# A change to a kernel

A Trainium2 kernel in raw Bass. Each change is traced through the code before it is run; then its result is given, and at the end why.

## The inputs

From the reference program:

~~~python
D_MODEL = 1024
BATCH = 1
SEQ = 512
DEPTH = 2
N_MEM = 256
N_MIXERS = 2
N_A = (DEPTH + 1) // 2
N_B = DEPTH // 2
MIX_WIDTH = D_MODEL
MEM_HEADS = 4
MEM_HEAD_DIM = MIX_WIDTH // 4 // MEM_HEADS
MEM_WIDTH = MEM_HEADS * MEM_HEAD_DIM
MIXER_WIDTH = MIX_WIDTH - MEM_WIDTH
GLA_HEADS = 4
GLA_DV = MIXER_WIDTH // GLA_HEADS
GLA_DK = GLA_DV // 2
GLA_HK = GLA_HEADS * GLA_DK
GLA_GATE_RANK = 16
GLA_GATE_TAU = 16.0
GLA_CHUNK = 64
GLA_IN = 2 * GLA_HK + MIXER_WIDTH + GLA_GATE_RANK + MEM_WIDTH + MIX_WIDTH
DIL_GROUPS = ((128, 1), (512, 4), (2048, 16))
DIL_HEADS = 6
DIL_HEAD_DIM = MIXER_WIDTH // DIL_HEADS
DIL_IN = len(DIL_GROUPS) * 3 * MIXER_WIDTH + MEM_WIDTH + MIX_WIDTH
ROPE_THETA = 500000.0
ROPE_DIM = DIL_HEAD_DIM // 4
NORM_EPS = 1e-6
CTX_LEN = 256
GRID_W = 64
HG_WIDTH = D_MODEL // 2
HG_DIM = 128
HG_HEADS = HG_WIDTH // HG_DIM
CHUNK = 64
DA_WIDTH = D_MODEL // 4
DA_HEADS = 4
DA_V = DA_WIDTH // DA_HEADS
DA_QK = DA_V // 2
Q_BLOCK = 128
FT_GROUPS = 4
def setup_inputs(seed=0):
    out = dict(first_inputs(seed))
    for name, value in second_inputs(seed + 1).items():
        if name != "x":
            out[name + "_2"] = value
    return out
def setup_inputs(seed=0):
    import zlib
    import numpy as np
    out = dict(_drawn_inputs(seed))
    spreads = {}
    factors = {'mem_norm_w': 8.0,
     'norm_w': 2.813,
     'b_gate': 2.694,
     'gla_norm_w': 5.505,
     'norm_g_2': 3.02,
     'hg_lb_logits_2': 8.0,
     'hg_onorm_2': 8.0,
     'da_subln_2': 8.0}
    for name, (base, spread) in spreads.items():
        noise = np.random.default_rng([zlib.crc32(name.encode()), seed]).standard_normal(out[name].shape)
        drawn = base * np.exp(spread * noise) if base else spread * noise
        out[name] = __import__('jax').numpy.asarray(drawn.astype(out[name].dtype))
    for name, factor in factors.items():
        out[name] = (out[name] * factor).astype(out[name].dtype)
    return out
~~~

## The kernel

This version passes the check below. Parts that the changes do not touch are left out, as marked.

~~~python
# ... lines 1 to 4 stand in the diff
import concourse.bass as bass
from concourse import mybir
F32 = mybir.dt.float32
F32R = mybir.dt.float32r
BF16 = mybir.dt.bfloat16
U16 = mybir.dt.uint16
ALU = mybir.AluOpType
ACT = mybir.ActivationFunctionType
AX = mybir.AxisListType.X
# ... lines 14 to 38 left out
        lo, hi = CW[name]
# ... lines 40 to 90 left out
        self.steps, self.count = [], Counter()
    def add(self, kind, *key):
        self.count[kind] += 1
        self.steps.append((kind, self.count[kind], key))
        return self.count[kind]
class Ring:
    def __init__(self, *aps):
        self.aps, self.until, self.busy, self.i = list(aps), [() for _ in aps], [False] * len(aps), 0
    def full(self):
        return all(self.busy)
    def take(self):
        assert not self.full()
        while self.busy[self.i % len(self.aps)]:
            self.i += 1
        j = self.i % len(self.aps)
        self.i += 1
        self.busy[j] = True
        return j, self.aps[j], self.until[j]
    def done(self, j, *points):
        self.until[j], self.busy[j] = points, False
# ... lines 111 to 113 left out
    def wait_ge(self, name, value):
        if self.met.get(name, 0) < value:
            self.met[name] = value
            self.o.wait_ge(self.sems(name), value)
    def wait_all(self, points):
        for name, value in points:
            self.wait_ge(name, value)
# ... lines 121 to 124 left out
    def activation(self, out, in_, func, **kw):
        need = ACT_SET.get(func)
        if need is not None and need != self.loaded:
            self.o.preload_act_table_set(need)
            self.loaded = need
        return self.o.activation(out, in_, func, **kw)
def interleave(jobs, width):
    live, jobs = [], list(jobs)
    while live or jobs:
        while jobs and len(live) < width:
            live.append(jobs.pop(0))
        for j in list(live):
            if next(j, "end") == "end":
                live.remove(j)
def together(lead, follow, rate, start=0):
    for _ in range(start):
        next(follow, None)
    due = 0
    for _ in lead:
        due += rate
        while due >= 1:
            due -= 1
            next(follow, None)
    for _ in follow:
        pass
class Chunk:
    def __init__(self, slot, view, ready, until, loads):
        self.slot, self.view, self.ready, self.until, self.loads = slot, view, ready, until, loads
class Proj:
    def __init__(self, out, pairs, need, until, copies, free):
        self.out, self.pairs, self.need, self.until, self.copies, self.free = out, pairs, need, until, copies, free
        self.n, self.done = 0, []
# ... lines 157 to 162 left out
        self.K, self.V, self.nt, self.q, self.dirs, self.v, self.outs, self.b = K, V, nt, q, dirs, v, outs, bufs
        self.pair, self.turn, self.prod, self.out, self.need, self.vneed = pair, turn, prod, out, need, vneed
        self.state, self.q_ready, self.steps, self.lv, self.am, self.slots = {}, {}, [], {}, {}, {}
        self.gate = None
        self.cum, self.kt, self.dec = {}, {}, {}
def build(nc, A, out, dump=None):
    with ExitStack() as ctx:
        made = {}
        def sem(name):
            if name not in made:
                made[name] = ctx.enter_context(nc.semaphore("s_" + name))
            return made[name]
        PS = ctx.enter_context(nc.psum_tensor("PS", [128, 8, 512], F32))[:, :, :]
        top = [-(-nc.sbuf_base // 32) * 32]
        def at(name, offset, cols, dt=F32):
# ... lines 178 to 185 left out
        MISC = sb("MISC", 128)
        STAT = sb("STAT", 64 * 8)
        X = sb("X", 4096)
        XC = sb("XC", 2048)
        HT = sb("HT", 8 * 768)
        WR = sb("WR", 2 * 4096)
        HNB = sb("HNB", 1024)
        EX = sb("EX", 4096)
        AR_AT = top[0]
        ARN = (nc.sbuf_usable_end - AR_AT) // 4
        AR = at("AR", AR_AT, ARN)
        XSP = nc.dram_tensor("x_spill", (128, 6144), F32, kind="Internal").ap()
        class Arena:
            def __init__(self, base=AR, size=ARN, at=0):
                self.at, self.base, self.size = at, base, size
            def get(self, cols):
                assert self.at + cols <= self.size, (self.at, cols, self.size)
                self.at += cols
                return self.base[:, self.at - cols:self.at]
# ... lines 205 to 212 left out
        MX = EX[:, 0:2048].rearrange("p (i n) -> p i n", i=2)
        hk = lambda k: HT3[:, k, :]
        xt = lambda i: X3[:, i, :] if i < 4 else XC3[:, i - 4, :]
        NBG, GNW, SUBC, LB = MISC[0:96, 0:4], MISC[:, 4:7], MISC[:, 7:9], MISC[:, 9:11]
# ... lines 217 to 228 left out
        def stat(base, size, n):
            j = 8 * (base + (n - 1) % size)
            return STAT[:, j:j + 8]
        bank = lambda b: PS[:, b, :]
        def banks(*ids):
            return Ring(*[bank(b) for b in ids])
        def pair(b):
            return PS[:, b:b + 2, :]
        P = Plan()
# ... lines 238 to 260 left out
        def proj(out_, pairs, chunk, need, until, copies, free=()):
# ... lines 262 to 278 left out
        def tok(act_k, i, chunk, c0, n, ring, need, dst, eng, scale=None, free=(), K=8):
# ... lines 280 to 284 left out
        def feat(act_k, lo, hi, chunk, c0, m, ring, need, dst, eng, scale=None, free=(), K=8):
# ... lines 286 to 317 left out
        ar = Arena()
# ... lines 319 to 321 left out
        ar = Arena()
# ... lines 323 to 326 left out
        th = norms([Norm(MX[:, i, :], [HT3], 128 * i, vec("mem_norm"), None, [("mem", 16)]) for i in range(2)])
# ... lines 328 to 383 left out
        def project_out(BRv, nb, tiles, gain, extra, wout, copy_to, need=None, after=None, taken=()):
# ... lines 385 to 422 left out
        def modulation(l, halves, mbank, tbank, halves_until=(), m_until=(), t_until=()):
            hring, mb, tb = Ring(*halves), Ring(bank(mbank)), Ring(bank(tbank))
            hring.until, mb.until, tb.until = [halves_until, halves_until], [m_until], [t_until]
            for c in range(12):
                w = load(A["w_mod_2"][l][:, 512 * c:512 * c + 512], 8, 512)
                jh, half, h_until = hring.take()
                j, m, until = mb.take()
                for p in proj(m[0:2, :], [(CV[:, k, :], w.view[:, k, :]) for k in range(8)], w, [], until,
                              [("d", half, m[0:2, :], None)], h_until):
                    yield
                mb.done(j, *p.done)
                yield
                j, t, until = tb.take()
                n = P.add("mod", l, c, half, t, until, p)
                hring.done(jh, ("mod_t", n))
                tb.done(j, ("mod_d", n))
        ar = Arena(at=first_base)
        BR1 = ar.get(4096).rearrange("p (i n) -> p i n", i=4)
        QM1 = ar.get(1024).rearrange("p (f n) -> p f n", f=2)
        qkf = ar.get(8 * 512).rearrange("p (f n) -> p f n", f=8)
        VG = ar.get(4 * 768).rearrange("p (i n) -> p i n", i=4)
        LGA = ar.get(4 * 512).rearrange("p (f n) -> p f n", f=4)
        at0 = ar.at
        GL = ar.get(512)
        WGU = ar.get(384)
# ... lines 448 to 460 stand in the diff
                jk, kh, kh_until = b["KH"].take()
                jt, kt, kt_until = b["KT"][d].take()
                js, sp, sp_until = b["SP"][d].take()
                jq, qh, qh_until = b["QH"][d].take()
                jd, dec, dec_until = b["DEC"][d].take()
                H.kt[d], H.dec[d] = kt, dec
                H.state[d] = dict(sp=sp[0:K, 0:nt * V].rearrange("p (i n) -> p i n", n=V), until=sp_until, at={})
                H.slots[d] = (jt, js, jq, jd)
                n = P.add("hp1", H, d, kh[0:K, 0:H.nt * 128], kh_until, dec, dec_until, qh[0:K, 0:nt * 128], qh_until)
                H.cum[d] = ("hp_c", n)
                yield
                n = P.add("hp2", H, d, kh[0:K, 0:128 * nt], qh[0:K, 0:128 * nt])
                H.q_ready[d] = (qh, ("hp_p", n))
                yield
                got = []
                for a in range(0, nt, 4):
                    e = min(nt, a + 4)
                    j, bk, until = H.turn.take()
                    m = P.add("hp3", H, d, a, e, kh, kt, bk, until, kt_until, ("hp_m", n))
                    H.turn.done(j, ("hp_v", m))
                    got.append(("hp_v", m))
                    yield
# ... lines 483 to 489 stand in the diff
                some = H.steps[g0:g0 + per]
                j, bk, until = H.turn.take()
                n = P.add("hp4", H, some, bk, until)
                yield
                for s_, (a, d) in enumerate(some):
                    order = H.dirs[d][3]
                    m = P.add("hp5", H, a, d, bk[0:K, V * s_:V * s_ + V], n)
                    H.state[d]["at"][order[a + 1]] = ("hp_u", m)
                    H.state[d]["last"] = ("hp_u", m)
# ... lines 499 to 506 stand in the diff
            for d in range(len(H.dirs)):
                j, xb, until = H.b["X"][d].take()
                n = P.add("hl1", H, i, d, xb, until)
                H.lv[i][d] = dict(j=j, xb=xb, exped=("hl_e", n))
        def levels_weigh(H, at_):
            i = H.outs[at_]
            for d in range(len(H.dirs)):
                n = P.add("hl2", H, i, d, H.lv[i][d])
                H.lv[i][d]["weighed"] = [("hl_p", n), ("hl_q", n)]
        def levels_multiply(H, i):
            for d in range(len(H.dirs)):
                L = H.lv[i][d]
# ... lines 519 to 522 left out
        def levels_reduce(H, i):
            H.am[i] = []
            for d in range(len(H.dirs)):
                if d:
                    yield
                L = H.lv[i][d]
                jm, M, m_until = H.b["M"].take()
# ... lines 530 to 540 left out
        def output_end(H, i, n, j, bk):
            m = P.add("hoe", H, i, bk, n)
# ... lines 543 to 548 stand in the diff
                if at_ + 1 < len(H.outs):
                    levels_begin(H, at_ + 1)
                yield
                late = i
# ... lines 553 to 558 left out
            n, j, bk = output(H, late)
            output_end(H, late, n, j, bk)
# ... lines 561 to 567 stand in the diff
        th = norms([Norm(X3[:, i, :], [HT3], 128 * i, vec("norm"), None, [("x", 16)]) for i in range(4)])
        r = banks(0, 1, 2, 3, 4, 5, 6, 7)
# ... lines 570 to 593 left out
        for h, H in enumerate(glas):
# ... lines 595 to 615 left out
        ar = Arena(at=first_base)
# ... lines 617 to 624 left out
        th = norms([Norm(X3[:, i, :], [HT3], 128 * i, vec("norm", 8), None, []) for i in range(4)])
# ... lines 626 to 632 left out
        tring = banks(5, 6)
        oring.until[0], tring.until[1] = r.until[1], r.until[0]
        SG, RT, SB, PTb = Ring(*SGs), Ring(*RTs), Ring(*SBs), Ring(*PTbs)
        sall, sall_until = PS[:, 0:3, :], [(("norm_m", 2 * P.count["norm2"]),)]
        lring.until[0] = sall_until[0]
# ... lines 638 to 667 left out
                    def late(sg=sg, jg=jg, n=n, s_=s_, i=i):
                        j, tb, until = tring.take()
                        eng = eng_of(i)
                        turn_counts["q" + eng] += 1
                        m = P.add("qturn", [sg[:, 128 * gg:128 * gg + 128] for gg in range(3)], tb, until, ("rope_d", n),
                                  QK[:, 3 * s_:3 * s_ + 3, 128 * i:128 * i + 128], eng, free)
                        SG.done(jg, ("qturn_p", m))
                        tring.done(j, ("qturn_" + eng, turn_counts["q" + eng]))
                        done.append(tring.until[j][0])
                    yield
            qk_done[h] = done
        class Att:
            pass
# ... lines 681 to 752 left out
        def scale_cols(ar, l, j, gc):
            cols = [ar.get(8) for _ in range(2)]
            for who in range(2):
                n = P.add("cols", cols[who], modcol(l, j, who), gc)
            return cols, ("cols", n)
        def add_normed(y, i, GV, need):
# ... lines 759 to 809 stand in the diff
            w2 = A["w_in_2"][l]
            gc = lambda j: gcol(l, j)
            ar = Arena()
            BR = ar.get(6 * 768).rearrange("p (i n) -> p i n", i=6)
            FTT = ar.get(2 * 768).rearrange("p (f n) -> p f n", f=2)
            base = ar.at
            cols, cneed = scale_cols(ar, l, 1, gc(0))
            th = norms([Norm(xt(i), [HT3], 128 * i, cols[i // 4], modcol(l, 0, i // 4), [cneed, *xneed]) for i in range(6)])
# ... lines 818 to 825 stand in the diff
                lring.until[b_] = (("norm_m", 2 * P.count["norm2"]),)
            w = load(w2[:, 2560:3072], 8, 512)
            for i in range(6):
# ... lines 829 to 836 left out
                j, tb, until = tring.take()
# ... lines 838 to 849 left out
            for who, (n, name, tiles0, off) in enumerate(((T, "k_dft", 0, 0), (TC, "k_dftc", 4, 512))):
# ... lines 851 to 863 left out
                for f in range(2):
                    j, bk, until = tring.take()
                    p = proj_now(bk[:, 0:n], [(cs64[:, 128 * c:128 * c + 128], PQ[:, c, f, 0:n]) for c in range(2)], None, ready, until,
                                 [(eng_of(f), FTT[:, f, off:off + n], bk[:, 0:n], None)])
# ... lines 868 to 875 stand in the diff
                    if b_:
                        return X[:, 768 * n:768 * n + 768] if n < 5 else XC[:, 768 * (n - 5):768 * (n - 4)]
# ... lines 878 to 898 stand in the diff
                w = load([(0, 128, w2[:, 128 * h:128 * h + 128]), (128, 128, w2[:, 1536 + 128 * h:1536 + 128 * h + 128]),
                          (256, 128, w2[:, 2048 + 128 * h:2048 + 128 * h + 128])], 8, 384)
# ... lines 901 to 923 left out
                w = load([(0, 128, w2[:, 512 + 128 * h:512 + 128 * h + 128]), (128, 128, w2[:, 1024 + 128 * h:1024 + 128 * h + 128])], 8, 256)
                yield
# ... lines 926 to 976 stand in the diff
            GV, gneed = residual_rows(ar, l, 2, gc(1))
            ON = vec("hg_onorm", l, 1)
# ... lines 979 to 990 left out
            TT = 128 * nt
# ... lines 992 to 995 left out
            HH = [k3(HR[:, 8 * TT * p_:8 * TT * (p_ + 1)], 8) for p_ in range(2)]
            xar = Arena(EX, 4096)
            cols, cneed = scale_cols(xar, l, 4, gc(2))
            tmps = [xar.get(512) for _ in range(2)]
            th = norms([Norm(xt(i), HH, 128 * i, cols[i // 4], modcol(l, 3, i // 4), [cneed]) for i in range(nt)], tmps)
# ... lines 1001 to 1098 left out
        def pe_program(e):
            mm = lambda o, l, r, start, stop: e.o.matmul(o, l, r, start=start, stop=stop, skip_group_check=True)
            def turn(bk, ins):
                for i, a in enumerate(ins):
                    m = e.o.transpose(bk[0:a.shape[1], 128 * i:128 * i + a.shape[0]], a, ident[0:a.shape[0], 0:a.shape[0]])
                return m
            def group(o, pairs):
                for i, (l, r) in enumerate(pairs):
                    m = mm(o, l, r, i == 0, i == len(pairs) - 1)
                return m
# ... lines 1109 to 1112 left out
                e.o.drain().then_inc(sem("fence"))
# ... lines 1114 to 1170 left out
            def hl3(n, H, i, d, L, until):
                k = H.dirs[d][0]
                x3 = L["xb"][0:H.K, :].rearrange("p (l n) -> p l n", l=7)
                sv = L["S"].rearrange("p b n -> p (b n)").rearrange("p (l n) -> p l n", l=8)
# ... lines 1175 to 1179 left out
            def ho(n, H, i, bk, until):
                e.wait_all(until)
                pairs = [(Am, H.v[i]) for _, Am, _ in H.am[i]]
                for _, _, ready in H.am[i]:
                    e.wait_ge(*ready)
                for d in range(len(H.dirs)):
                    if i in H.state[d]["at"]:
                        e.wait_ge(*H.state[d]["at"][i])
                        e.wait_ge(*H.q_ready[d][1])
                        pairs.append((H.q_ready[d][0][0:H.K, 128 * i:128 * i + 128], H.state[d]["sp"][:, i, :]))
                group(bk[:, 0:H.V], pairs).then_inc(sem("ho"))
            def qturn(n, ins, tb, until, ready, to, eng, free):
                e.wait_ge(*ready)
                e.wait_all(until)
                turn(tb, ins).then_inc(sem("qturn_p"))
# ... lines 1195 to 1200 left out
            def da_t(n, a, x, lo, hi, tb, until, eng):
                e.wait_ge("da_e", x)
                e.wait_all(until)
                turn(tb, [a.p[:, 128 * j:128 * j + 128] for j in range(lo, hi)]).then_inc(sem("da_t"))
            def da_o(n, a, x, groups, ob, until, to):
                e.wait_all(groups)
                e.wait_all(until)
                group(ob[:, 0:128], [(a.t[:, 128 * j:128 * j + 128], a.v[j]) for j in range(a.nk)]).then_inc(sem("da_o"))
            def rr(n, gv, cl, dg, c):
                b = (n - 1) % 2
                e.wait_ge("rr_a" if b else "rr_d", (n - 1) // 2)
# ... lines 1212 to 1233 stand in the diff
                    for sp_, (lo, hi) in enumerate(spans):
                        p = ubank[q_, sp_][1]
                        for kk in range(2):
                            k = 2 * c + kk
                            first = c == 0 and kk == 0 and not (sp_ == 1 and q_ % 2 == 1)
# ... lines 1239 to 1251 left out
            return dict(setup=setup, fence=fence, norm2=norm2, pj0=pj0, pj1=pj1, ma_s=ma_s, ma_t=ma_t, ma_o=ma_o, turn=turn_, mod=mod,
                        gl=gl, hp3=hp3, hp4=hp4, hl3=hl3, ho=ho, qturn=qturn, da_s=da_s, da_t=da_t, da_o=da_o, rr=rr, df_s=df_s,
                        df_t=df_t, df_o=df_o, up=up, dn=dn, dump=dumped(e))
        def act_program(e):
            def rstd(st, n, count, name, v):
                e.wait_ge(name, v)
                e.activation(st[:, n:2 * n], st[:, 0:n], ACT.Ln, scale=1.0 / count, bias=eps).then_inc(sem(name))
                e.wait_ge(name, v + 1)
                e.activation(st[:, n:2 * n], st[:, n:2 * n], ACT.Exp, scale=-0.5).then_inc(sem(name))
# ... lines 1261 to 1270 left out
                e.o.drain().then_inc(sem("fence"))
# ... lines 1272 to 1344 left out
            def qturn(n, ins, tb, until, ready, to, eng, free):
                if eng == "a":
# ... lines 1347 to 1349 left out
                    e.activation(to, tb[:, 0:128 * w].rearrange("p (g n) -> p g n", g=w), ACT.Copy).then_inc(sem("qturn_a"))
            def da_x(n, a):
# ... lines 1352 to 1354 left out
                e.activation(p, p, ACT.Exp, bias=st[:, 1:2], accum_out=st[:, 2:3]).then_inc(sem("da_e"))
            def da_t(n, a, x, lo, hi, tb, until, eng):
                if eng == "a":
                    e.wait_ge("da_t", n)
                    e.wait_all(a.t_until)
                    e.activation(a.t[:, 128 * lo:128 * hi], tb[:, 0:128 * (hi - lo)], ACT.Copy).then_inc(sem("da_ca"))
            def fnorm(n, i):
                st = stat(28, 4, n)
                e.activation(HNB, X3[:, i, :], ACT.Square, accum_out=st[:, 0:1]).then_inc(sem("fn_a"))
                rstd(st, 1, D, "fn_a", 3 * n - 2)
            def rr(n, gv, cl, dg, c):
                if n % 2 == 0:
                    e.wait_ge("rr_p", 4 * n)
                    e.activation(gv, bank(1), ACT.Copy).then_inc(sem("rr_a"))
            def an(n, y, x, gv, need):
                st = stat(32, 4, n)
                e.wait_all(need)
# ... lines 1372 to 1393 stand in the diff
                e.activation(kf, lg, ACT.Sigmoid, scale=-1.0).then_inc(sem("hg_s"))
                e.activation(lg, lg, ACT.Sigmoid).then_inc(sem("hg_s"))
            def hq(n, q, ready):
# ... lines 1397 to 1404 left out
            def cv(n, o, src, ready, until):
                e.wait_ge(*ready)
                e.wait_all(until)
                e.activation(o[:, 0], src, ACT.Copy).then_inc(sem("cv_a"))
# ... lines 1409 to 1414 left out
            def gt_end(n, late, a_until):
                hi, lo, v, m, _ = late
# ... lines 1417 to 1422 left out
        def dve_program(e):
            tt, ts, stt, copy = e.o.tensor_tensor, e.o.tensor_scalar, e.o.scalar_tensor_tensor, e.o.tensor_copy
# ... lines 1425 to 1468 left out
                e.o.drain().then_inc(sem("fence"))
# ... lines 1470 to 1653 left out
            def da_t(n, a, x, lo, hi, tb, until, eng):
# ... lines 1655 to 1662 left out
            def da_o(n, a, x, groups, ob, until, to):
                e.wait_ge("da_o", n)
                e.wait_ge("da_r", x)
                ts(to, ob[:, 0:128], stat(20, 8, x)[:, 3:4], None, ALU.mult).then_inc(sem("da_f"))
            def fnorm(n, i):
# ... lines 1668 to 1671 left out
            def rr_c(n, to, m, g):
                tt(to, m, g, ALU.mult).then_inc(sem("rr_c"))
            def rr(n, gv, cl, dg, c):
                e.wait_ge("rr_c", c)
                for k in range(4):
                    e.wait_ge("rr_p", 4 * (n - 1) + k - 1)
                    ts(dg[k % 2], ident, cl[:, k:k + 1], None, ALU.mult).then_inc(sem("rr_g"))
                if n % 2:
                    e.wait_ge("rr_p", 4 * n)
                    copy(gv, bank(0)).then_inc(sem("rr_d"))
            def cols(n, to, m, g):
                stt(to, m, 1.0, g, ALU.add, ALU.mult).then_inc(sem("cols"))
            def an(n, y, x, gv, need):
                st = stat(32, 4, n)
                e.wait_ge("an_a", 3 * n)
                e.wait_all(need)
# ... lines 1688 to 1717 stand in the diff
            def hg(n, lg, kf, low, onem, ready, free):
                e.wait_ge("hg_s", 2 * n - 1)
                ts(kf, kf, onem, None, ALU.mult).then_inc(sem("hg_k"))
                e.wait_ge("hg_s", 2 * n)
                ts(lg, lg, onem, low, ALU.mult, ALU.add).then_inc(sem("hg_u"))
                e.wait_ge("hg_u", n)
                ts(lg, lg, 1e-19, None, ALU.max).then_inc(sem("hg_l"))
            def cv(n, o, src, ready, until):
                e.wait_ge(*ready)
                e.wait_ge("cv_a", n)
                tt(o[:, 1], src, o[:, 0].bitcast(F32), ALU.subtract).then_inc(sem("cv_d"))
            def gt(n, v, pg, pu, up_n, until, late, a_until):
# ... lines 1730 to 1732 left out
                tt(v, v, pu, ALU.mult).then_inc(sem("gt_m"))
            def gt_end(n, late, a_until):
                hi, lo, v, m, _ = late
                e.wait_ge("gt_h", m)
                tt(lo, v, hi.bitcast(F32), ALU.subtract).then_inc(sem("gt_l"))
            def dn(n, o, ac, tk, bk, need, y, first, before):
                e.wait_ge("dn", n)
                if first:
                    copy(y, bk).then_inc(sem("dn_d"))
                else:
                    e.wait_ge("dn_d", before)
                    tt(y, y, bk, ALU.add).then_inc(sem("dn_d"))
            return dict(setup=setup, fence=fence, norm1=norm1, norm2=norm2, pj1=pj1, ma_x=ma_x, ma_t=ma_t, ma_f=ma_f, ga=ga, turn=turn_, mod=mod,
                        gl=gl, hp1=hp1, hp2=hp2, hp5=hp5, hl1=hl1, hl2=hl2, hl4=hl4, hoe=hoe, rope_d=rope_d, rope_a=rope_a, qturn=qturn,
                        da_x=da_x, da_t=da_t, da_o=da_o, fnorm=fnorm, rr_c=rr_c, rr=rr, cols=cols, an=an, df_x=df_x, df_w=df_w, df_o=df_o,
                        df_f=df_f, qzero=qzero, hg=hg, cv=cv, gt=gt, gt_end=gt_end, dn=dn, dump=dumped(e))
        def pool_program(e):
            tt = e.o.tensor_tensor
            def fence(n):
                e.o.drain().then_inc(sem("fence"))
                e.wait_ge("fence", 4 * n)
            def hp2(n, H, d, kh, qh):
                e.wait_ge("hp_x", n)
                tt(qh, H.q, qh, ALU.mult).then_inc(sem("hp_p"))
# ... lines 1757 to 1765 left out
        def sp_program(e):
            def setup(n):
                for to, src in CONST_LOADS:
                    e.o.dma_start(to, src).then_inc(sem("const"), 16)
                e.o.dma_start(MX, A["mem"].rearrange("o (i p) n -> p (o i) n", p=128)).then_inc(sem("mem"), 16)
                e.o.dma_start(X3, A["x"].rearrange("o (i p) n -> p (o i) n", p=128)).then_inc(sem("x"), 16)
                e.o.dma_start(XC3, A["ctx_2"].rearrange("o (i p) n -> p (o i) n", p=128)).then_inc(sem("xc"), 16)
# ... lines 1773 to 1776 left out
            def ld(n, name, to, src, fences, need):
# ... lines 1778 to 1783 left out
            def store(n, fences):
# ... lines 1785 to 1787 left out
                e.wait_ge("dump", 16 * P.count["dump"])
# ... lines 1789 to 1793 left out
        rows = {"mem_norm": A["mem_norm_w"].rearrange("(a n) -> a n", n=128),
# ... lines 1795 to 1808 left out
        CONST_LOADS += [(LAMR[:, 128 * l:128 * l + 128],
                         A["da_lambda_2"][l:l + 1].rearrange("o a n -> o (a n)").broadcast_to([128, 128])) for l in range(2)]
        CONST_N = 16 * len(CONST_LOADS)
# ... lines 1812 to 1818 stand in the diff
            for kind, n, key in P.steps:
                if kind in handlers:
# ... lines 1821 to 1824 left out
def kernel(**inputs):
# ... lines 1826 to 1830 left out
    arrays, A = {}, {}
    for name in _INS:
        a = _np.ascontiguousarray(inputs[name])
        arrays[f"in_{name}"] = a
        A[name] = nc.dram_tensor(f"in_{name}", a.shape, _mybir.dt.from_np(a.dtype), kind="ExternalInput").ap()
    for name, a in zip(("k_const", "k_dft", "k_dftc", "k_mask"), shape_tables()):
        arrays[name] = a
        A[name] = nc.dram_tensor(name, a.shape, _mybir.dt.from_np(a.dtype), kind="ExternalInput").ap()
# ... lines 1839 to 1842 left out
~~~

## The check

Each version is built for the chip and then run in the instruction-level simulator with its race detector on. The run must end, and the outputs must be finite and agree with the reference within bounds. A version can fail by a data race, a semaphore race, a deadlock, NaN or inf, wrong values, a read of memory that it has not written, or a refusal by the build. The simulator fills memory that was never written with NaN and refuses most reads of bytes that still belong to an earlier tile.

## Change 1, to the kernel above

~~~diff
--- before.py
+++ after.py
@@ -1,4 +1,5 @@
 import math
+import itertools
 from collections import Counter
 from contextlib import ExitStack
 import numpy as np
@@ -448,13 +449,16 @@
         TMP = ar.get(2 * 512).rearrange("p (f n) -> p f n", f=2)
         PBs, PTs = [ar.get(256) for _ in range(4)], [ar.get(256) for _ in range(4)]
         ar.at = at0
-        def rec_bufs(ar, K, V, nt, nd, mask):
+        def rec_bufs(K, V, nt, nd, mask, early, late):
             TT = 128 * nt
-            both = dict(X=[Ring(*[ar.get(7 * 128) for _ in range(2)]) for _ in range(nd)], KH=Ring(ar.get(TT)),
-                        M=Ring(*[ar.get(1024) for _ in range(2)]), A=Ring(*[ar.get(128) for _ in range(2 * nd)]),
-                        mask=ar.get(512 * nd).bitcast(BF16), mask_need=mask)
-            return [dict(both, KT=[Ring(ar.get(K * nt)) for _ in range(nd)], SP=[Ring(ar.get(nt * V)) for _ in range(nd)],
-                         QH=[Ring(ar.get(TT)) for _ in range(nd)], DEC=[Ring(ar.get(8)) for _ in range(nd)]) for _ in range(2)]
+            def own(get):
+                return dict(KT=[Ring(get(K * nt)) for _ in range(nd)], SP=[Ring(get(nt * V)) for _ in range(nd)],
+                            QH=[Ring(get(TT)) for _ in range(nd)], DEC=[Ring(get(8)) for _ in range(nd)])
+            both = dict(KH=Ring(early(TT)), mask=early(512 * nd).bitcast(BF16), mask_need=mask)
+            first = own(early)
+            both.update(X=[Ring(*[late(7 * 128) for _ in range(2)]) for _ in range(nd)], M=Ring(*[late(1024) for _ in range(2)]),
+                        A=Ring(*[late(128) for _ in range(2 * nd)]))
+            return [dict(both, **first), dict(both, **own(late))]
         def prepare(H):
             K, V, nt, b = H.K, H.V, H.nt, H.b
             for d, (k, lg, rev, order) in enumerate(H.dirs):
@@ -483,7 +487,6 @@
                 b["KH"].done(jk, ("hp_t", m))
                 H.state[d]["kt_ready"] = got[-1]
                 H.steps += [(a, d) for a in range(nt - 1)]
-            levels_begin(H, 0)
             H.steps.sort()
             per = 512 // V
             for g0 in range(0, len(H.steps), per):
@@ -499,8 +502,6 @@
                     b["KT"][d].done(H.slots[d][0], ("hp_g", n))
                     b["DEC"][d].done(H.slots[d][3], ("hp_u", m))
                 H.turn.done(j, ("hp_u", m))
-            levels_weigh(H, 0)
-            yield
         def levels_begin(H, at_):
             i = H.outs[at_]
             H.lv[i] = {}
@@ -543,6 +544,8 @@
             H.out.done(j, ("hoe", m))
         def recur(H):
             late = None
+            levels_begin(H, 0)
+            levels_weigh(H, 0)
             for at_, i in enumerate(H.outs):
                 levels_multiply(H, i)
                 end = (late, *output(H, late)) if late is not None else None
@@ -561,7 +564,7 @@
             for d in range(len(H.dirs)):
                 H.b["SP"][d].done(H.slots[d][1], ("ho", n))
                 H.b["QH"][d].done(H.slots[d][2], ("ho", n))
-        gb = rec_bufs(ar, 96, 192, 4, 1, ("mask", 16))
+        gb = rec_bufs(96, 192, 4, 1, ("mask", 16), Arena(at=ar.at + 5768).get, ar.get)
         n = P.count["fence"]
         P.add("ld", "mask", gb[0]["mask"].bitcast(U16), A["k_mask"][:, 0:1024], n, ())
         P.add("ld", "wgu", WGU[0:16, :], A["w_gate_up"].rearrange("o a n -> (o a) n"), n, ())
@@ -759,51 +762,42 @@
             P.add("an", y, xt(i), GV[:, 0 if i < 4 else 1, :], need)
         arp = con("arope").rearrange("p (c i a n) -> p c i a n", c=2, i=4, a=2)
         cs64 = con("cs64")
-        RATE = (1.05, 1.35)
+        RATE, FILL = ((1.2, 1.05, 1.05, 1), (0.8, 1.35, 1.35, 1)), ((0.4, 0.75), (0, 0.9))
         xneed = [("xc", 16)]
         spilled = [0]
-        def attention_stage(l, both, nt, QKT, DV, BR):
-            sring, tring = Ring(pair(0), pair(2)), banks(4, 5)
-            PA, PTb = Ring(*PAs), Ring(*PTds)
-            def job(i, h):
-                lat = i < 4
-                a = Att()
-                a.keys, a.nk, a.l = ([(0, 512), (512, 768)] if lat else [(512, 768)]), (6 if lat else 2), l
-                while PA.full() or PTb.full():
-                    yield
-                jp, a.p, a.p_until = PA.take()
-                jt, a.t, a.t_until = PTb.take()
-                a.n = []
-                for m_ in range(2):
-                    while sring.full():
-                        yield
-                    j, s_, until = sring.take()
-                    f, o = h // 2, (h % 2) * 64 + 32 * m_
-                    sv = s_.rearrange("p b n -> p (b n)")
-                    n = P.add("df_s", sv, [(QKT[o:o + 32, f, 128 * i:128 * i + 128], QKT[o:o + 32, 2 + f, lo:hi]) for lo, hi in a.keys], until)
-                    yield
-                    a.n.append(P.add("df_x", a, m_, sv, n))
-                    sring.done(j, ("df_e", a.n[-1]))
-                yield
-                n = P.add("df_w", a)
-                yield
-                for lo in range(0, a.nk, 4):
-                    hi = min(a.nk, lo + 4)
-                    j, tb, until = tring.take()
-                    m = P.add("df_t", a, lo, hi, tb, until, n)
-                    tring.done(j, ("df_c", m))
-                yield
-                k0 = 0 if lat else 4
-                j, ob, until = tring.take()
-                n = P.add("df_o", a, [DV[:, k0 + j_, 64 * h:64 * h + 64] for j_ in range(a.nk)], ob, until, m)
-                tring.done(j, ("df_y", n))
-                PTb.done(jt, ("df_o", n))
-                yield
-                n = P.add("df_q", a, n)
-                yield
-                n = P.add("df_f", a, n, BR[:, i, 512 + 64 * h:576 + 64 * h])
-                PA.done(jp, ("df_f", n))
-            return [job(i, h) for i in range(nt) for h in range(4)]
+        def attention_stage(l, tiles, QKT, DV, BR, PAs, PTds, SQ, fill):
+            def finish(a):
+                P.add("df_t", a)
+                fill(a.i)
+                P.add("df_o", a)
+                if a.h == 3:
+                    P.add("df_q", a, SQ)
+            last, ended = None, None
+            for i in tiles:
+                for h in range(4):
+                    a = Att()
+                    a.i, a.h, a.l = i, h, l
+                    a.spans, a.k0, a.nk = ([(0, 512), (512, 768)], 0, 6) if i < 4 else ([(512, 768)], 4, 2)
+                    n = P.count["df_s"]
+                    a.p, a.t = PAs[n % 2], PTds[n % 2]
+                    f, o = h // 2, (h % 2) * 64
+                    a.q = [QKT[o + 32 * m:o + 32 * m + 32, f, 128 * i:128 * i + 128] for m in range(2)]
+                    a.k = [QKT[o + 32 * m:o + 32 * m + 32, 2 + f, :] for m in range(2)]
+                    a.v = [DV[:, a.k0 + j, 64 * h:64 * h + 64] for j in range(a.nk)]
+                    a.o, a.rows = BR[:, i, 512 + 64 * h:576 + 64 * h], BR[:, i, 512:768]
+                    P.add("df_s", a)
+                    P.add("df_x", a)
+                    fill(i)
+                    P.add("df_w", a)
+                    if last:
+                        finish(last)
+                    fill(i)
+                    if ended:
+                        P.add("df_f", ended)
+                    ended = last if last and last.h == 3 else None
+                    last = a
+            finish(last)
+            P.add("df_f", last)
         for l in range(2):
             both = l == 0
             nt = 6 if both else 4
@@ -818,8 +812,9 @@
             U = ar.get(6 * 256).rearrange("p (i n) -> p i n", i=6)
             QKT = ar.get(4 * 768).rearrange("p (f n) -> p f n", f=4)
             DV = ar.get(6 * 256).rearrange("p (i n) -> p i n", i=6)
+            PAs, PTds = [ar.get(1536) for _ in range(2)], [ar.get(768) for _ in range(2)]
+            early_at = ar.at
             SG, RT = Ring(*[ar.get(512) for _ in range(2)]), Ring(*[ar.get(1024) for _ in range(2)])
-            PAs, PTds = [ar.get(1536) for _ in range(3)], [ar.get(768) for _ in range(3)]
             PQ = ar.get(2 * 2 * 512).rearrange("p (c f n) -> p c f n", c=2, f=2)
             lring, tring = banks(0, 1, 2, 3), banks(4, 5)
             for b_ in range(4):
@@ -868,8 +863,13 @@
                     tring.done(j, *p.done)
                 pq_until = (("pj", p.n),)
             fence()
-            da = attention_stage(l, both, nt, QKT, DV, BR)
-            ar.at = base
+            n = P.count["fence"]
+            P.add("ld", "spill", XSP[:, 0:4096], X, n, ())
+            spilled[0] += 16
+            if both:
+                P.add("ld", "spill", XSP[:, 4096:6144], XC, n, ())
+                spilled[0] += 16
+            ends, ar.at = ar.size, base
             sets = []
             for b_ in range(2):
                 def get(n, b_=b_):
@@ -878,21 +878,25 @@
                     return EX[:, 768 * n:768 * n + 768] if n < 5 else ar.get(768)
                 t6 = [get(n) for n in range(7)]
                 sets.append((t6[0], t6[1:3], t6[3:5], t6[5].rearrange("p (i n) -> p i n", i=6), t6[6].rearrange("p (i n) -> p i n", i=6)))
-            set_until = [(), ()]
-            hb = rec_bufs(ar, 128, 128, 6, 2, ("mask", 16 * (l + 2)))
+            set_until = [(), (("spill", spilled[0]),)]
+            early, beside = Arena(at=early_at), Arena(at=ar.at, size=early_at)
+            def late(cols):
+                return (beside if beside.at + cols <= early_at else early).get(cols)
+            hb = rec_bufs(128, 128, 6, 2, ("mask", 16 * (l + 2)), early.get, late)
+            SQ = AR[:, early.at - 256:early.at]
+            P.add("ld", "mask", hb[0]["mask"].bitcast(U16), A["k_mask"], n, ())
             spans = [(0, 512), (512, 768)]
-            started = set()
             prr = banks(6, 7)
             hpair, hturn, hout = Ring(pair(0), pair(2)), banks(4), banks(5)
             heads = []
             for h in range(4):
                 QF, KF, LG, VH, GH = sets[h % 2]
                 H = Head(128, 128, 6, QF, [(KF[0], LG[0], 0, [4, 5, 0, 1, 2, 3]), (KF[1], LG[1], 1, [5, 4, 3, 2, 1, 0])],
-                         [VH[:, i, :] for i in range(6)], list(range(nt)), hb[h % 2], hpair, hturn, None, hout, [], [])
+                         [VH[:, i, :] for i in range(6)], list(range(nt)), hb[h % 2], hpair, hturn if h else prr, None, hout, [], [])
                 H.to = [BR[:, i, 128 * h:128 * h + 128] for i in range(nt)]
                 H.gate = [GH[:, i, :] for i in range(nt)]
                 heads.append(H)
-            def project(h, w2=w2, both=both, l=l, sets=sets, heads=heads, prr=prr, started=started, th=th, set_until=set_until):
+            def project(h, prep=iter(()), w2=w2, both=both, l=l, sets=sets, heads=heads, prr=prr, th=th, set_until=set_until):
                 QF, KF, LG, VH, GH = sets[h % 2]
                 H = heads[h]
                 free = set_until[h % 2]
@@ -926,51 +930,46 @@
                 for d in range(2):
                     P.add("hl", LG[d], n - 1 + d)
                 H.need += [("hl", P.count["hl"]), ("hg_k", n), ("hq", nq)] + ([] if both else [("qzero", P.count["qzero"])])
-                prep = prepare(H)
                 for i in range(6):
                     j, bk, until = prr.take()
                     p = proj_now(bk[:, 0:256], [(hk(k)[:, 128 * i:128 * i + 128], w.view[:, k, :]) for k in range(8)], w, th, until,
                                  [("a", VH[:, i, :], bk[:, 0:128], None), ("a", GH[:, i, :], bk[:, 128:256], None)], free)
                     prr.done(j, *p.done)
-                    if h:
-                        next(prep)
-                        if i % 3 == 2:
-                            next(prep)
+                    next(prep, None)
+                    if i % 3 == 2:
+                        next(prep, None)
                     yield
                 H.vneed += [p.done[-1]]
                 P.add("hv", GH.rearrange("p i n -> p (i n)"), p.done[-1])
                 H.gneed = ("hv", P.count["hv"])
-                started.add(h)
-                if h == 0:
-                    yield
                 yield from prep
             def main(h, heads=heads, set_until=set_until):
                 yield from recur(heads[h])
                 set_until[h % 2] = (("hoe", P.count["hoe"]), ("ho", P.count["ho"]), ("hl_p", P.count["hl2"]), ("hl_q", P.count["hl2"]))
-            first = project(0)
-            def ahead():
-                while 0 not in started:
-                    next(first)
-                    yield
-            interleave(da[:3] + [ahead()] + da[3:], 4)
+            filling = itertools.chain(project(0), prepare(heads[0]), project(1))
+            due = [0]
+            def fill(i, filling=filling, due=due, l=l):
+                due[0] += FILL[l][i < 4]
+                while due[0] >= 1:
+                    due[0] -= 1
+                    next(filling, None)
+            attention_stage(l, [4, 5, 0, 1, 2, 3] if both else [0, 1, 2, 3], QKT, DV, BR, PAs, PTds, SQ, fill)
+            for _ in filling:
+                pass
             fence()
-            n = P.count["fence"]
-            P.add("ld", "mask", hb[0]["mask"].bitcast(U16), A["k_mask"], n, ())
-            P.add("ld", "spill", XSP[:, 0:4096], X, n, ())
-            P.add("ld", "spill", XSP[:, 4096:6144], XC, n, ())
-            spilled[0] += 32
-            set_until[1] = (("spill", spilled[0]),)
-            interleave([first], 1)
-            def later_mod(set_until=set_until, prr=prr):
-                return modulation(1, [EX[0:2, 512 * i:512 * i + 512] for i in range(2)], 6, 7, set_until[0], prr.until[0], prr.until[1])
+            def later_mod(prr=prr):
+                return modulation(1, [HNB[0:2, 512:1024], XC[0:2, 1536:2048]], 6, 7, (), prr.until[0], prr.until[1])
+            follow = [itertools.chain(prepare(heads[1]), later_mod() if both else ()),
+                      project(2, prepare(heads[2])), project(3, prepare(heads[3])), iter(())]
             for h in range(4):
-                follow = project(h + 1) if h < 3 else later_mod() if both else iter(())
-                together(main(h), follow, RATE[l], 1)
+                together(main(h), follow[h], RATE[l][h], 1)
             fence()
             n = P.count["fence"]
             P.add("ld", "spill", X, XSP[:, 0:4096], n, (("spill", spilled[0]),))
-            P.add("ld", "spill", XC, XSP[:, 4096:6144], n, ())
-            spilled[0] += 32
+            spilled[0] += 16
+            if both:
+                P.add("ld", "spill", XC, XSP[:, 4096:6144], n, ())
+                spilled[0] += 16
             xneed = [("spill", spilled[0])]
             ar.at = base
             Y = ar.get(6 * 1024).rearrange("p (i n) -> p i n", i=6)
@@ -1212,22 +1211,23 @@
                 for k in range(4):
                     e.wait_ge("rr_g", 4 * (n - 1) + k + 1)
                     mm(bank(b)[:, 128 * k:128 * k + 128], ones, dg[k % 2], True, True).then_inc(sem("rr_p"))
-            def df_s(n, sv, pairs, until):
-                e.wait_all(until)
-                c = 0
-                for q, k in pairs:
-                    w = k.shape[1]
-                    m = e.o.matmul(sv[:, c:c + w], q, k, start=True, stop=True)
-                    c += w
+            def df_s(n, a):
+                e.wait_ge("df_e", 2 * (n - 1))
+                for lo, hi in a.spans:
+                    b = 0 if lo == a.spans[0][0] else 1
+                    for m_ in range(2):
+                        m = e.o.matmul(bank(2 * m_ + b)[:, 0:hi - lo], a.q[m_], a.k[m_][:, lo:hi], start=True, stop=True)
                 m.then_inc(sem("df_s"))
-            def df_t(n, a, lo, hi, tb, until, w):
-                e.wait_ge("df_w", w)
-                e.wait_all(until)
-                turn(tb, [a.p[:, 128 * j:128 * j + 128] for j in range(lo, hi)]).then_inc(sem("df_t"))
-            def df_o(n, a, vals, ob, until, c):
-                e.wait_ge("df_c", c)
-                e.wait_all(until)
-                group(ob[:, 0:64], [(a.t[:, 128 * j:128 * j + 128], vals[j]) for j in range(a.nk)]).then_inc(sem("df_o"))
+            def df_t(n, a):
+                e.wait_ge("df_w", n)
+                e.wait_ge("df_c", n - 1)
+                e.wait_ge("df_y", n - 1)
+                for lo in range(0, a.nk, 4):
+                    m = turn(bank(4 + lo // 4), [a.p[:, 128 * j:128 * j + 128] for j in range(lo, min(a.nk, lo + 4))])
+                m.then_inc(sem("df_t"))
+            def df_o(n, a):
+                e.wait_ge("df_c", n)
+                group(bank(5)[:, 256:320], [(a.t[:, 128 * j:128 * j + 128], a.v[j]) for j in range(a.nk)]).then_inc(sem("df_o"))
             def up(n, o, c, HH, ubank, spans, need):
                 e.wait_all(need)
                 for q_ in range(4):
@@ -1372,22 +1372,23 @@
                 e.wait_ge("an_y", n - 4)
                 e.activation(HNB, y, ACT.Square, accum_out=st[:, 0:1]).then_inc(sem("an_a"))
                 rstd(st, 1, D, "an_a", 3 * n - 2)
-            def df_x(n, a, m_, sv, s):
-                st = stat(36, 8, a.n[0])
-                e.wait_ge("df_m", n)
-                e.wait_all(a.p_until)
-                e.activation(a.p[:, 768 * m_:768 * m_ + 128 * a.nk], sv[:, 0:128 * a.nk], ACT.Exp, bias=st[:, m_:m_ + 1],
-                             scale=32.0 ** -0.5, accum_out=st[:, 2 + m_:3 + m_]).then_inc(sem("df_e"))
-            def df_t(n, a, lo, hi, tb, until, w):
+            def df_x(n, a):
+                st = stat(36, 8, n)
+                e.wait_ge("df_t", n - 2)
+                for m_ in range(2):
+                    e.wait_ge("df_m", 2 * n - 1 + m_)
+                    sv = PS[:, 2 * m_:2 * m_ + 2, :].rearrange("p b n -> p (b n)")[:, 0:128 * a.nk]
+                    e.activation(a.p[:, 768 * m_:768 * m_ + 128 * a.nk], sv, ACT.Exp, bias=st[:, m_:m_ + 1], scale=32.0 ** -0.5,
+                                 accum_out=st[:, 2 + m_:3 + m_]).then_inc(sem("df_e"))
+            def df_t(n, a):
                 e.wait_ge("df_t", n)
-                e.wait_all(a.t_until)
-                e.activation(a.t[:, 128 * lo:128 * hi], tb[:, 0:128 * (hi - lo)], ACT.Copy).then_inc(sem("df_c"))
-            def df_q(n, a, o):
-                st = stat(44, 8, n)
-                e.wait_ge("df_y", o)
-                e.wait_ge("df_f", n - 8)
-                e.activation(a.p[:, 64:128], a.p[:, 0:64], ACT.Square, accum_out=st[:, 0:1]).then_inc(sem("df_q"))
-                rstd(st, 1, 64, "df_q", 3 * n - 2)
+                e.wait_ge("df_o", n - 2)
+                for lo in range(0, a.nk, 4):
+                    hi = min(a.nk, lo + 4)
+                    m = e.activation(a.t[:, 128 * lo:128 * hi], bank(4 + lo // 4)[:, 0:128 * (hi - lo)], ACT.Copy)
+                m.then_inc(sem("df_c"))
+            def df_q(n, a, sq):
+                rstd(stat(44, 8, n), 4, 64, "df_q", 4 * n - 3)
             def hg(n, lg, kf, low, onem, ready, free):
                 e.wait_ge(*ready)
                 e.wait_all(free)
@@ -1688,30 +1689,36 @@
                 stt(y, y, st[:, 1:2], gv, ALU.mult, ALU.mult).then_inc(sem("an_y"))
                 e.wait_ge("an_y", n)
                 tt(x, x, y, ALU.add)
-            def df_x(n, a, m_, sv, s):
-                st = stat(36, 8, a.n[0])
-                e.wait_ge("df_s", s)
-                e.wait_ge("df_w", AN_W[id(a)] - 4)
-                e.o.tensor_reduce(st[:, m_:m_ + 1], sv[:, 0:128 * a.nk], AX, ALU.max).then_inc(sem("df_v"))
-                e.wait_ge("df_v", n)
-                ts(st[:, m_:m_ + 1], st[:, m_:m_ + 1], -(32.0 ** -0.5), None, ALU.mult).then_inc(sem("df_m"))
+            def df_x(n, a):
+                st = stat(36, 8, n)
+                e.wait_ge("df_s", n)
+                for m_ in range(2):
+                    sv = PS[:, 2 * m_:2 * m_ + 2, :].rearrange("p b n -> p (b n)")[:, 0:128 * a.nk]
+                    e.o.tensor_reduce(st[:, m_:m_ + 1], sv, AX, ALU.max).then_inc(sem("df_v"))
+                    e.wait_ge("df_v", 2 * n - 1 + m_)
+                    ts(st[:, m_:m_ + 1], st[:, m_:m_ + 1], -(32.0 ** -0.5), None, ALU.mult).then_inc(sem("df_m"))
             def df_w(n, a):
-                st = stat(36, 8, a.n[0])
-                e.wait_ge("df_e", a.n[1])
+                st = stat(36, 8, n)
+                e.wait_ge("df_e", 2 * n)
                 e.o.reciprocal(st[:, 4:6], st[:, 2:4]).then_inc(sem("df_r"))
-                e.wait_ge("df_r", 3 * n - 2)
-                ts(st[:, 5:6], st[:, 5:6], LB[:, a.l:a.l + 1], None, ALU.mult).then_inc(sem("df_r"))
-                e.wait_ge("df_r", 3 * n - 1)
+                e.wait_ge("df_r", 2 * n - 1)
                 p0, p1 = a.p[:, 0:128 * a.nk], a.p[:, 768:768 + 128 * a.nk]
-                ts(p1, p1, st[:, 5:6], None, ALU.mult).then_inc(sem("df_r"))
-                e.wait_ge("df_r", 3 * n)
+                ts(p1, p1, st[:, 5:6], LB[:, a.l:a.l + 1], ALU.mult, ALU.mult).then_inc(sem("df_r"))
+                e.wait_ge("df_r", 2 * n)
                 stt(p0, p0, st[:, 4:5], p1, ALU.mult, ALU.subtract).then_inc(sem("df_w"))
-            def df_o(n, a, vals, ob, until, c):
+            def df_o(n, a):
                 e.wait_ge("df_o", n)
-                copy(a.p[:, 0:64], ob[:, 0:64]).then_inc(sem("df_y"))
-            def df_f(n, a, q, to):
-                e.wait_ge("df_q", 3 * q)
-                ts(to, a.p[:, 0:64], stat(44, 8, q)[:, 1:2], None, ALU.mult).then_inc(sem("df_f"))
+                copy(a.o, bank(5)[:, 256:320]).then_inc(sem("df_y"))
+            def df_q(n, a, sq):
+                st = stat(44, 8, n)
+                e.wait_ge("df_y", 4 * n)
+                tt(sq, a.rows, a.rows, ALU.mult).then_inc(sem("df_q"))
+                e.wait_ge("df_q", 4 * n - 3)
+                e.o.tensor_reduce(st[:, 0:4], sq.rearrange("p (h n) -> p h n", h=4), AX, ALU.add).then_inc(sem("df_q"))
+            def df_f(n, a):
+                e.wait_ge("df_q", 4 * n)
+                v = a.rows.rearrange("p (h n) -> p h n", h=4)
+                tt(v, v, stat(44, 8, n)[:, 4:8].unsqueeze(2).broadcast_to([128, 4, 64]), ALU.mult)
             def qzero(n, q, free):
                 e.wait_all(free)
                 e.o.memset(q, 0.0).then_inc(sem("qzero"))
@@ -1812,7 +1819,6 @@
         lbw = [SC[:, 128 + 8 * i:136 + 8 * i].rearrange("p (d a) -> p d a", d=2) for i in range(6)]
         LAM_AT, LB_AT = (8, 12), 17
         DEC_N = {(id(k_[0]), k_[1]): n_ for kind, n_, k_ in P.steps if kind == "hp1"}
-        AN_W = {id(k_[0]): n_ for kind, n_, k_ in P.steps if kind == "df_w"}
         for engine, wrap, program in ((nc.tensor, Queue, pe_program), (nc.scalar, ActQueue, act_program),
                                       (nc.vector, Queue, dve_program), (nc.gpsimd, Queue, pool_program), (nc.sync, Queue, sp_program)):
             handlers = program(wrap(engine, sem))
~~~

### Trace

1. The diff, in order.
- `itertools` is imported.
- `rec_bufs` takes two allocators, early and late.
- `levels_begin(H, 0)` and `levels_weigh(H, 0)` move from `prepare` to `recur`.
- The first-layer buffers `gb` get an arena at `ar.at + 5768`.
- `RATE` becomes per head and per layer, and a per-layer `FILL` is added.
- `attention_stage` is rewritten as a straight pipeline over PSUM banks 0 to 5 with `SQ`.
- `PAs` and `PTds` shrink to two each and move before `SG`/`RT`.
- The spills of `X` and `XC` and the mask load move before the attention.
- `heads[0]` turns through banks 6 and 7.
- `project` takes a `prep` iterator, and `later_mod` moves to head 0 with new halves.
- The PE, ACT and DVE handlers `df_s`, `df_x`, `df_w`, `df_t`, `df_o`, `df_q` and `df_f` are rewritten.
- `AN_W` goes.

2. `gb` space. The late cuts are X 2*896 = 1792, M 2048, A 256, then own 384+768+512+8 = 1672. The total is 5768 columns, exactly the early offset, so the two allocators do not overlap. The mask sits in the early part, above the temporaries `GL`, `WGU`, `TMP`, `PBs` and `PTs` (3968 columns as printed). Closed for the printed lines.

3. Second-half buffers. Set 0 places its last two 768-column tiles from `base`, over `cols` and `U`, whose use ends before the fence. `U` ends at or after base+1536, so `QKT` is untouched. The `beside` arena overlaps `QKT`, `DV`, `PAs` and `PTds`, but only late buffers go there, and they are first used after the second fence. `KH`, the mask and the first `own` lie from `early_at` up, over `SG`, `RT` and `PQ`, all before the first fence. `SQ` is the last 256 columns of `early`, in late buffers if the late cuts spilled there. Which ones depends on `base`, which the printed lines do not total.

4. Spills. For l=0 `spilled` is 32 after both stores. `set_until[1]` names 32, so set 1, which lies in `X` and `XC`, is written only after both complete. For l=1 only `X` is stored, and `XC` is not needed afterwards since `nt` is 4. The counts run 32, 64, 80, 96. They match the waits.

5. Score pipeline. PE `df_s` n waits `df_e >= 2(n-1)`, since ACT increments `df_e` twice per job. n=1 waits 0, n=2 waits 2, n=24 waits 46. Banks: m_=0 uses 0 and 1, m_=1 uses 2 and 3. The increment rides on the last matmul, and the Trainium skill's TensorE page states that matmuls complete in program order. DVE `df_x` waits `df_s >= n` and raises `df_v` to 2n-1 and 2n. ACT waits `df_m >= 2n-1` and 2n. DVE's rewrite of the st slot comes eight jobs later. Does DVE's read of banks 0 to 3 end before PE's next write? ACT's exp waits on `df_m`, which follows the reduction, so `df_e` covers it.

6. Weights and turns. `df_r` is incremented twice per job by DVE: reciprocal gives 2n-1, and the scaled p1 gives 2n. Both waits match. `df_t` on PE waits `df_w >= n`, `df_c >= n-1` and `df_y >= n-1`, so banks 4 and 5 are free of the previous copies. ACT's `df_t` waits `df_t >= n` and `df_o >= n-2` for the two-deep `a.t`. ACT's `df_x` waits `df_t >= n-2` for the two-deep `a.p`. The output goes to bank 5 columns 256 to 319, after `df_c >= n`, and the turns there take columns 0 to 255. These close.

7. Normalization, `df_q`. DVE does, for n=1:
`e.wait_ge("df_y", 4 * n)`, then `tt(sq, ...)` with `then_inc(sem("df_q"))`, giving 1. It then waits `df_q >= 4n-3 = 1` and runs `tensor_reduce(st[:, 0:4], ...)` with `then_inc(sem("df_q"))`, giving 2. ACT calls `rstd(stat(44, 8, n), 4, 64, "df_q", 4 * n - 3)`. `rstd` starts with `e.wait_ge(name, v)`, so ACT waits for 1. Does that cover the reduction? The reduction only completes at value 2. The existing uses confirm the convention: in `fnorm`, Square raises `fn_a` to 3n-2, and `rstd` is given exactly 3n-2, the value after the producer of `st[:, 0:1]`. Here the producer is the second increment, so the needed value is 4n-2.

8. Following it for n=1. ACT has nothing else to wait for in `df_q`. Once the squares land, `df_q` is 1, and both DVE's `tensor_reduce` and ACT's `Ln` of `st[:, 0:4]` are released together. ACT reads the four columns that DVE is writing, and no wait relates them. Within `df_q`, `df_y >= 4` is waited on only by DVE, and it precedes the squares anyway. For n=2 both are released at 5 in the same way, and for n=6 at 21.

9. The second wait in `rstd` is v+1 = 2. It can be met by the reduction's increment or by that of `Ln`, two unordered increments, so `Exp` may also start before `Ln` finishes. The same error is therefore also a semaphore race, one instruction later. `df_f` waits 4n = 4, the full total of 1+1+2, so there is no deadlock. `stat(44, ...)` has no other printed writer for columns 0 to 3, so the early read may also find unwritten bytes.

10. Remaining place: `later_mod` uses banks 6 and 7 through its own rings, and `project(2)` then takes from `prr`, whose `until` knows nothing of `mod_d`. PE's last `mod` step waits for the copy out of bank 6, which covers that bank. For bank 7 the order rests on which bank `prr` gives next and on whether a main step separates them, and the lines deciding that are left out. It stays a possible second race.

11. Forecast. The wait at 4n-3 is one increment short on every schedule and is met at the first `df_q`, the end of the first tile of l=0. Its first consequence is ACT's read of `st[:, 0:4]` unordered with DVE's write. The ambiguous wait at 4n-2, a read of unwritten bytes and wrong values follow behind. A data race is the expected first report, with a semaphore race as the nearest alternative.

Verdict before the run: it fails with a data race (chance of passing: 4 in 100).

### Result

The version deadlocked.

~~~text
DeadlockException: Deadlock detected!
simulate(): machine quiescent with 58 timeline(s) still parked — deadlock:
  core 0 I-13191: parked on SemWait { wait: SyncWait { sync_type: semaphore, id: 196, ant_name: Some("s_df_q"), wait_mode: sem_ge_imm, wait_value: Some(1), wait_reg: None }, receive_overhead_ns: 8 }
  core 0 I-17857: parked on SemWait { wait: SyncWait { sync_type: semaphore, id: 154, ant_name: Some("s_df_e"), wait_mode: sem_ge_imm, wait_value: Some(12), wait_reg: None }, receive_overhead_ns: 7 }
[cut]
~~~

## Trying a fix

The cut message shows a wait for `s_df_q` >= 1 and one for `s_df_e` >= 12. The change adds a `df_q` handler to `dve_program`, but its returned dict keeps `df_f=df_f, qzero=qzero` with no `df_q=df_q`, so the squares and sums are never issued. ACT's first `df_q` therefore waits for 1 in `rstd`, with no increment ahead of it. That step stands after `df_w` 5, so ACT never reaches `df_x` 6, and DVE's `df_w` 6 waits for `df_e` >= 2*6 = 12. The repair has to register the handler. The same handshake also holds the slip of steps 7 to 9: squares give 4n-3 and sums 4n-2, so `rstd` must start at 4n-2. `Ln` then gives 4n-1 and `Exp` 4n, the value that `df_f` awaits.

~~~diff
--- before.py
+++ after.py
@@ -1389,5 +1389,5 @@
                 m.then_inc(sem("df_c"))
             def df_q(n, a, sq):
-                rstd(stat(44, 8, n), 4, 64, "df_q", 4 * n - 3)
+                rstd(stat(44, 8, n), 4, 64, "df_q", 4 * n - 2)
             def hg(n, lg, kf, low, onem, ready, free):
                 e.wait_ge(*ready)
@@ -1753,5 +1753,5 @@
                         gl=gl, hp1=hp1, hp2=hp2, hp5=hp5, hl1=hl1, hl2=hl2, hl4=hl4, hoe=hoe, rope_d=rope_d, rope_a=rope_a, qturn=qturn,
                         da_x=da_x, da_t=da_t, da_o=da_o, fnorm=fnorm, rr_c=rr_c, rr=rr, cols=cols, an=an, df_x=df_x, df_w=df_w, df_o=df_o,
-                        df_f=df_f, qzero=qzero, hg=hg, cv=cv, gt=gt, gt_end=gt_end, dn=dn, dump=dumped(e))
+                        df_q=df_q, df_f=df_f, qzero=qzero, hg=hg, cv=cv, gt=gt, gt_end=gt_end, dn=dn, dump=dumped(e))
         def pool_program(e):
             tt = e.o.tensor_tensor
~~~

With the handler registered, each tile raises `df_q` four times in one chain: squares, sums, `Ln`, `Exp`. Every wait names the total its producer leaves, and DVE's inputs come through `df_y` >= 4n. No buffer or plan step is added. The remaining risk is what the deadlock hid: bank 7 between the last `mod` and `project(2)`, which rests on left-out lines, and the placement of `SQ`. Both look likely to hold, but neither is closed by printed lines. Chance of passing: 77 in 100.

The patched version failed with a data race.

~~~text
PsumBankConflict: PSUM bank conflict (core 0): DVE READ(PS) and the earlier PE WRITE(PS) both use PSUM bank 7, partitions 0-31, and nothing orders them: the earlier instruction is PE instruction #3298 and engine DVE is only synchronized with PE instructions through #3294. Two engines may not access one 2048-byte PSUM bank within the same 32-partition quadrant at the same time, reads included and whether or not their bytes overlap (here partitions 0-127 on PE and 0-127 on DVE): the bank is one single-ported RAM per partition and the hardware does not arbitrate. On trn2 the NEFF runs to completion and NRT reports TRAINIUM_NC_ERROR_TYPE_PSUM_COLLISION (NRT_EXEC_COMPLETED_WITH_ERR, code 1004), a colliding read can return corrupted data and a colliding Activation or DVE write is mostly dropped; measured for every pairing of a PE write, an Activation read or write and a DVE read or write in one block, clean across quadrants and across banks. Order the two with a semaphore wait, or put them on different banks. (neuron-cc's scheduler fences such pairs, in a pass concourse does not run; Tile 
~~~

### A second try, on top of the first

The deadlock is gone, so the first cause held; a second fault that it hid now shows, the possible race of step 10. PE wrote bank 7 at #3298, while the DVE read is ordered only behind PE #3294. `later_mod` builds its rings from `prr.until` but returns nothing to `prr`. `prepare(heads[0])` takes `prr` four times in `hp3` and three times in `hp4`, seven in all; the projections likely take an even number. `project(2)` then starts on bank 7 while `mod_d` still reads the last transposes, likely #3294. The change moved `later_mod` from the end of the stage, before a fence, to head 0. The repair must hand the last `mod_d` to `prr` once the modulation ends; a fence would stop every engine. Bank 6 gets the same point.

~~~diff
--- before.py
+++ after.py
@@ -959,5 +959,6 @@
             fence()
             def later_mod(prr=prr):
-                return modulation(1, [HNB[0:2, 512:1024], XC[0:2, 1536:2048]], 6, 7, (), prr.until[0], prr.until[1])
+                yield from modulation(1, [HNB[0:2, 512:1024], XC[0:2, 1536:2048]], 6, 7, (), prr.until[0], prr.until[1])
+                prr.until[:] = [(("mod_d", P.count["mod"]),)] * 2
             follow = [itertools.chain(prepare(heads[1]), later_mod() if both else ()),
                       project(2, prepare(heads[2])), project(3, prepare(heads[3])), iter(())]
~~~

`together` drains `later_mod` before `project(2)` starts, so its first take of either bank waits for the final `mod_d`, whose DVE step stands earlier in the plan; no cycle arises. The generator now reads `prr.until` at its first step, before anything takes from `prr` again, so the values are the same. What stays open is a later fault not yet reached, such as the use of `HNB` columns 512 to 1023 beside left-out lines. Chance of passing: 82 in 100.

The patched version passed the check.

The runs confirm the missing entry and the hand-back to `prr`. They did not test the 4n-2 hunk or the bank 6 point alone, and the patched version was not run on a chip. The patch cures both faults; all that it gives up is `project(2)` overlapping the last copy out of bank 7. The even count was guessed at left-out lines. The first try's "neither is closed by printed lines" is wrong for `SQ`: the printed cuts place it in a `QH` buffer of `heads[1]`, which is first written after the second fence. "a fence would stop every engine" is wrong: four engines meet at it (`4 * n`), SP not among them.

## Why change 1 failed

Two rules decide. From `if kind in handlers`: an engine issues nothing for a kind that its returned dictionary lacks. Before the change `df_q` was ACT's alone and raised its own first count. From the Trainium skill's PSUM page: two engines' accesses to one bank and quadrant need ordering. Before it, a fence followed `later_mod`. A chip would hang at the first fault, because no instruction in the program can meet ACT's wait.

The trace in hindsight. Step 7 went wrong with "DVE does, for n=1". It assumed that a defined handler is issued, although the return dictionary and `if kind in handlers` are both printed. Steps 8 and 9 built on increments that never existed, so "there is no deadlock" in step 9 was false. Step 11 inherited the error: neither race that it forecast could be the first report.

Step 3 was wrong to say that the spilled late cuts depend on `base`. By the printed cuts, `beside` holds 9232 columns whatever `base` is. X, M, A, KT and SP take 9216 of them, each 768-column `QH` goes to `early`, and the two `DEC` cuts fill the last 16. `SQ` is thus the end of the second of those `QH` buffers.

The defect found at `4 * n - 3` is real but was masked. Once DVE issues its part, `Ln` would be released by the squares' increment, before the reduction is known to be complete. Both hunks went in together, so that fault alone was not run.

Step 10's doubt was right. The run after the first try failed on bank 7, and the patched version, which hands the last `mod_d` back to `prr.until`, passed. The printed loops of `prepare(heads[0])` already gave seven takes from `prr`, a count the step could have made.

To carry over. When a change adds a handler for an engine in a kernel that dispatches by name under `if kind in handlers`, check that the engine's returned dictionary lists it before counting its increments. A forgotten entry drops the work silently and starves every wait on it. When a second user borrows a ring's banks, check that its last release points go back to that ring, or that something else, such as a fence, orders the ring's next user after them.
